# Two-layer modulated transformer trunk: pooling mixer, latent attention, gated feed-forward

A Trainium2 kernel in Tile, and a series of changes to it. Each change is traced through the code, then its result is given.

The kernel keeps the activations of 256 tokens in the tile x and runs two layers on them: a windowed pooling mixer and then latent attention, each followed by a gated feed-forward network over 11 chunks of 512 columns. The weights of the attention and of the feed-forward networks are loaded by sync, split into a high and a low float32r part by act and dve, and multiplied in three matmuls per product on pe into one-bank PSUM tiles of the eight-slot tag ps. The modulation vectors are made by background units, each adding one or two 128-row blocks of a weight matrix; pump, tick and plan place these units between the units of the main work, and their results land in cols or in gate tiles of the one-slot tag gate. Tile derives the waits from the order of the code, so a vector must be produced by a unit that stands before its first reader, and a gate tile must be read to the end before the next one is first written.

## The inputs

The reference program's inputs, by name, type and shape:

~~~text
x: float32 [1, 256, 2048]
c: float32 [1, 2048]
positions: int32 [1, 256]
mod_w: float32 [2, 2048, 12288]
mod_b: float32 [2, 12288]
norm_mix: float32 [2, 2048]
norm_ffn: float32 [2, 2048]
pool_w: float32 [1, 4, 512, 512]
pool_scale: float32 [1, 2048]
kv_mod_w: float32 [2048, 4096]
kv_mod_b: float32 [4096]
kv_in_norm: float32 [2048]
w_dkv: float32 [2048, 512]
kv_norm: float32 [512]
w_uk: float32 [512, 2048]
w_uv: float32 [512, 2048]
w_kr: float32 [2048, 64]
w_dq: float32 [1, 2048, 512]
q_norm: float32 [1, 512]
w_uq: float32 [1, 512, 3072]
w_o: float32 [1, 2048, 2048]
ffn_gate: float32 [2, 2048, 5632]
ffn_up: float32 [2, 2048, 5632]
ffn_down: float32 [2, 5632, 2048]
final_norm: float32 [2048]
~~~

## The kernel

This version passes the check below.

~~~python
from contextlib import ExitStack, nullcontext
import numpy as np
import concourse.bass as bass
import concourse.tile as tile
from concourse import mybir
from concourse._compat import with_exitstack
F32 = mybir.dt.float32
F32R = mybir.dt.float32r
I32 = mybir.dt.int32
AF = mybir.ActivationFunctionType
ALU = mybir.AluOpType
AX = mybir.AxisListType
P = 128
T = 256
NT = T // P
D = 2048
KD = D // P
CH = 512
ND = D // CH
F = 5632
NF = F // CH
H = 16
NOPE = 128
ROPE = 64
HALF = ROPE // 2
QH = NOPE + ROPE
LORA = 512
KL = LORA // P
SCALE = QH ** -0.5
EPS = 1e-6
WINDOWS = (2, 4, 8, 16)
NEG = -1e30
MAGIC = 12582912.0
C_ID = 0
C_MASK = C_ID + P
C_SWAP = C_MASK + P
C_FREQ = C_SWAP + P
C_SIGN = C_FREQ + 1
C_END = C_SIGN + 1
BAND_W = T + P
FFN_STEPS = "p0 p1 t0 p2 t1 p3 t2 p4 p5 d0 t3 t4 p6 t5 d1 p7 t6 p8 t7 p9 t8 d2 p10 t9 t10 d3".split()
BEGUN = 5
GM_PE = (KD - 2, KD - 1)
G0_UNITS, G1_UNITS = 18, 18
LATE, MLA_LATE, WO_LATE = 2, 10, 8
V_C, V_NM, V_NF, V_KVIN, V_KVN, V_QN, V_END = 0, 16, 48, 80, 96, 100, 104
def shape_constants():
    con = np.zeros((P, C_END), np.float32)
    con[:, C_ID:C_ID + P] = np.eye(P, dtype=np.float32)
    q = np.arange(P)
    con[:, C_MASK:C_MASK + P] = np.where(q[None, :] <= q[:, None], 0.0, NEG)
    con[q, C_SWAP + (q ^ HALF)] = 1.0
    freq = (10000.0 ** (-np.arange(0, ROPE, 2, dtype=np.float64) / ROPE)).astype(np.float32)
    con[:, C_FREQ] = freq[q % HALF]
    con[:, C_SIGN] = np.where(q % ROPE < HALF, -1.0, 1.0)
    band = np.zeros((P, len(WINDOWS), BAND_W), np.float32)
    t = np.arange(T)
    for g, w in enumerate(WINDOWS):
        lag = t[None, :] - t[:, None]
        cnt = np.minimum(t + 1, w).astype(np.float32)
        full = np.where((lag >= 0) & (lag < w), np.float32(1.0) / cnt[None, :], np.float32(0.0))
        full = (full - np.eye(T, dtype=np.float32)).astype(np.float32)
        band[:, g, :T] = full[:P]
        band[:, g, T:] = full[P:, P:]
    return con, band.reshape(P, -1)
@with_exitstack
def tile_trunk(ctx: ExitStack, tc: tile.TileContext, a: dict, out: bass.AP):
    nc = tc.nc
    sync, act, dve, pe, pool = nc.sync, nc.scalar, nc.vector, nc.tensor, nc.gpsimd
    const = ctx.enter_context(tc.tile_pool(name="const", bufs=1))
    work = ctx.enter_context(tc.tile_pool(name="work", bufs=1))
    psum = ctx.enter_context(tc.tile_pool(name="psum", bufs=8, space=bass.MemoryType.PSUM))
    n_names = [0]
    def nm(s):
        n_names[0] += 1
        return f"{s}_{n_names[0]}"
    def raw_t(shape, dt=F32):
        return work.tile(shape, dt, tag="raw", bufs=6, name=nm("raw"))
    def hl_t(shape, dt=F32R):
        return work.tile(shape, dt, tag="hl", bufs=6, name=nm("hl"))
    def act_t(shape, dt=F32R):
        return work.tile(shape, dt, tag="act", bufs=8, name=nm("act"))
    def t2k(shape, dt=F32):
        return work.tile(shape, dt, tag="t2k", bufs=7, name=nm("t2k"))
    def small(shape, dt=F32, bufs=4):
        return work.tile(shape, dt, tag="sm", bufs=bufs, name=nm("sm"))
    def ps_t():
        return psum.tile([P, CH], F32, tag="ps", name=nm("ps"))
    con = const.tile([P, C_END], F32, name="con")
    sync.dma_start(con, a["con"])
    ident = con[:, C_ID:C_ID + P]
    mask = con[:, C_MASK:C_MASK + P]
    swap = con[:, C_SWAP:C_SWAP + P]
    ones = const.tile([P, P], F32, name="ones")
    pool.memset(ones, 1.0)
    mhalf = const.tile([P, NT], F32, name="mhalf")
    pool.memset(mhalf, -0.5)
    vrows = t2k([V_END, P])
    sync.dma_start(vrows[V_C:V_C + 16], a["c"].rearrange("b (r q) -> (b r) q", q=P))
    sync.dma_start(vrows[V_NM:V_NM + 32], a["norm_mix"].rearrange("l (r q) -> (l r) q", q=P))
    sync.dma_start(vrows[V_NF:V_NF + 32], a["norm_ffn"].rearrange("l (r q) -> (l r) q", q=P))
    sync.dma_start(vrows[V_KVIN:V_KVIN + 16], a["kv_in_norm"].rearrange("(r q) -> r q", q=P))
    sync.dma_start(vrows[V_KVN:V_KVN + 4], a["kv_norm"].rearrange("(r q) -> r q", q=P))
    sync.dma_start(vrows[V_QN:V_QN + 4], a["q_norm"].rearrange("l (r q) -> (l r) q", q=P))
    vps = ps_t()
    pe.transpose(vps[:, :V_END], vrows, ident[:V_END, :V_END])
    vcol = const.tile([P, V_END], F32, name="vcol")
    dve.tensor_copy(vcol, vps[:, :V_END])
    s_col = const.tile([P, KD], F32, name="s_col")
    act.activation(s_col, vcol[:, V_C:V_C + KD], AF.Silu)
    x = const.tile([P, NT, D], F32, name="x")
    cols = const.tile([P, 10, KD], F32, name="cols")
    class Part:
        def __init__(self, w, b, done):
            self.w, self.b, self.done, self.kt = w, b, done, 0
        def unit(self):
            if self.kt == 0:
                self.acc = work.tile([P, D], F32, tag="acc", bufs=2, name=nm("acc"))
                pool.memset(self.acc, 0.0)
                sync.dma_start(self.acc[0:1, :], self.b)
            r = raw_t([P, D])
            sync.dma_start(r, self.w[self.kt * P:(self.kt + 1) * P, :])
            self.add(r)
            self.kt += 1
            if self.kt == KD:
                self.done(self.acc)
        def add(self, r):
            dve.scalar_tensor_tensor(out=self.acc, in0=r, scalar=s_col[:, self.kt:self.kt + 1],
                                     in1=self.acc, op0=ALU.mult, op1=ALU.add)
    class SharedPart(Part):
        def add(self, r):
            if self.kt == 0:
                self.banks = [ps_t() for _ in range(ND)]
            if self.kt not in GM_PE:
                super().add(r)
                return
            if self.kt == KD - 2:
                for j in range(ND):
                    pe.matmul(self.banks[j], lhsT=ones, rhs=self.acc[:, j * CH:(j + 1) * CH],
                              start=GM_PE[0] == KD - 2, stop=False)
            rep = t2k([P, P])
            act.activation(rep, ones, AF.Copy, scale=s_col[:, self.kt:self.kt + 1])
            for j in range(ND):
                pe.matmul(self.banks[j], lhsT=rep, rhs=r[:, j * CH:(j + 1) * CH], start=self.kt == GM_PE[0] < KD - 2,
                          stop=self.kt == KD - 1)
    class BlockPart:
        def __init__(self, w, b, col, done, shared):
            self.w, self.b, self.col, self.done, self.shared, self.kt = w, b, col, done, shared, 0
            self.banks = None
        def unit(self):
            pick = slice(self.col, self.col + CH)
            if self.kt == 0:
                self.acc = work.tile([P, 2, CH], F32, tag="acc", bufs=2, name=nm("acc"))
                pool.memset(self.acc, 0.0)
                sync.dma_start(self.acc[0:1], self.b.rearrange("o (i n) -> o i n", i=2)[:, :, pick])
                if self.shared:
                    self.banks = [ps_t() for _ in range(2)]
            r = raw_t([P, 2, 2, CH])
            rows = self.w[self.kt * P:(self.kt + 2) * P, :].rearrange("(k p) (i n) -> p k i n", p=P, i=2)
            for k in range(2):
                sync.dma_start(r[:, k], rows[:, k, :, pick])
            for k in range(2):
                s_ = s_col[:, self.kt + k:self.kt + k + 1]
                if self.shared and k == 1:
                    for i in range(2):
                        pe.matmul(self.banks[i][0:1, :], lhsT=s_, rhs=r[:, k, i, :], start=self.kt == 0,
                                  stop=self.kt == KD - 2)
                else:
                    dve.scalar_tensor_tensor(out=self.acc, in0=r[:, k], scalar=s_, in1=self.acc,
                                             op0=ALU.mult, op1=ALU.add)
            self.kt += 2
            if self.kt == KD:
                self.done(self.acc, self.banks)
    def to_cols(fin):
        def done(acc):
            pt = ps_t()
            for j in range(KD):
                pe.matmul(pt[:, j:j + 1], lhsT=acc[:, j * P:(j + 1) * P], rhs=ones[:, 0:1], start=True, stop=True)
            fin(pt[:, :KD])
        return done
    def shift_to(i):
        return to_cols(lambda pt: dve.tensor_copy(cols[:, i, :], pt))
    def scale_to(i, g):
        return to_cols(lambda pt: dve.scalar_tensor_tensor(
            out=cols[:, i, :], in0=pt, scalar=1.0, in1=vcol[:, g:g + KD], op0=ALU.add, op1=ALU.mult))
    gates = {}
    def gate_to(name):
        def done(acc):
            g = work.tile([P, D], F32, tag="gate", bufs=1, name=nm("gate"))
            for j in range(ND):
                pt = ps_t()
                js = slice(j * CH, (j + 1) * CH)
                pe.matmul(pt, lhsT=ones, rhs=acc[:, js], start=True, stop=True)
                act.activation(g[:, js], pt, AF.Copy)
            gates[name] = g
        return done
    def mod_part(l, i, done):
        cs = slice(i * D, (i + 1) * D)
        return Part(a["mod_w"][l][:, cs], a["mod_b"][l:l + 1, cs], done)
    def kv_part(i, done):
        cs = slice(i * D, (i + 1) * D)
        return Part(a["kv_mod_w"][:, cs], a["kv_mod_b"][None, cs], done)
    C_SM0, C_AM0, C_SF0, C_AF0, C_SKV, C_AKV, C_SM1, C_AM1, C_SF1, C_AF1 = range(10)
    background = []
    def push(part, units=KD):
        background.extend([part] * units)
    def pump(n):
        for _ in range(min(n, len(background))):
            background.pop(0).unit()
    rate, credit, goal = [0.0], [0.0], [10 ** 6]
    def tick():
        credit[0] += rate[0]
        while credit[0] >= 1.0:
            credit[0] -= 1.0
            if len(background) > goal[0]:
                pump(1)
    def plan(left, units):
        pump(len(background) - goal[0])
        goal[0], credit[0] = left, 0.0
        rate[0] = (len(background) - left) / units if units else 0.0
    def split(r, shape):
        tick()
        hi, lo = hl_t(shape), hl_t(shape)
        with tc.high_priority(offset=100):
            act.activation(hi, r, AF.Copy)
        with tc.high_priority(offset=100):
            dve.tensor_tensor(out=lo, in0=r, in1=hi.bitcast(F32), op=ALU.subtract)
        return hi, lo
    early = {}
    def w_unit(src):
        if repr(src) in early:
            return early.pop(repr(src))
        shape = [P, KL, src.shape[1]]
        r = raw_t(shape)
        sync.dma_start(r, src.rearrange("(k p) n -> p k n", p=P))
        return split(r, shape)
    def w_early(src):
        early[repr(src)] = w_unit(src)
    def mm3(dst, sh, sl, wh, wl, first, last):
        pe.matmul(dst, lhsT=sh, rhs=wl, start=first, stop=False)
        pe.matmul(dst, lhsT=sh, rhs=wh, start=False, stop=False)
        pe.matmul(dst, lhsT=sl, rhs=wh, start=False, stop=last)
    def proj_unit(banks, t_, hi, lo, first, last):
        order = [(k, tok) for k in range(KL) for tok in range(NT)]
        if last:
            order.sort(key=lambda o: o[1])
        for k, tok in order:
            ts_ = slice(tok * P, (tok + 1) * P)
            mm3(banks[tok], t_[:, 0, k, ts_], t_[:, 1, k, ts_], hi[:, k, :], lo[:, k, :],
                first and k == 0, last and k == KL - 1)
    def proj(src, tiles):
        banks = [ps_t() for _ in range(NT)]
        for u in range(len(tiles)):
            hi, lo = w_unit(src[u * CH:(u + 1) * CH, :])
            proj_unit(banks, tiles[u], hi, lo, u == 0, u == len(tiles) - 1)
        return banks
    ssq = [None]
    def stat_start():
        ssq[0] = work.tile([P, NT, ND], F32, tag="ssq", bufs=2, name=nm("ssq"))
    def stat_piece(tok, j):
        junk = work.tile([P, CH], mybir.dt.bfloat16, tag="junk", bufs=1, name=nm("junk"))
        act.activation(junk, x[:, tok, j * CH:(j + 1) * CH], AF.Square, accum_out=ssq[0][:, tok, j:j + 1])
    def rsqrt_mean(dst, ss, n):
        v = small([P, NT])
        dve.tensor_scalar(out=v, in0=ss, scalar1=1.0 / n, scalar2=EPS, op0=ALU.mult, op1=ALU.add)
        pool.tensor_tensor(out=dst, in0=v, in1=mhalf, op=ALU.pow)
    def stat_finish():
        with tc.high_priority(offset=2000):
            ss = small([P, NT])
            dve.tensor_reduce(out=ss, in_=ssq[0], axis=AX.X, op=ALU.add)
            rstd = work.tile([P, NT], F32, tag="rstd", bufs=2, name=nm("rstd"))
            rsqrt_mean(rstd, ss, D)
        return rstd
    def scaled(rstd, j):
        pieces = []
        for tok in range(NT):
            xr = t2k([P, CH])
            dve.tensor_scalar(out=xr, in0=x[:, tok, j * CH:(j + 1) * CH], scalar1=rstd[:, tok:tok + 1], scalar2=None,
                              op0=ALU.mult)
            pieces.append(xr)
        return pieces
    def diagonals(rstd):
        dg = t2k([P, NT, P])
        for tok in range(NT):
          with urgent():
            dve.tensor_scalar(out=dg[:, tok, :], in0=ident, scalar1=rstd[:, tok:tok + 1], scalar2=None, op0=ALU.mult)
        return dg
    def modulated(dg, j, targets):
        with urgent() if j == 0 else nullcontext():
            return modulated_(dg, j, targets)
    def modulated_(dg, j, targets):
        tiles = [act_t([P, 2, KL, T]) for _ in targets]
        for h2 in range(2):
            pt = ps_t().rearrange("p (k t) -> p k t", k=2)
            for kk in range(2):
                for tok in range(NT):
                    d0 = j * CH + (2 * h2 + kk) * P
                    pe.matmul(pt[:, kk, tok * P:(tok + 1) * P], lhsT=x[:, tok, d0:d0 + P], rhs=dg[:, tok, :],
                              start=True, stop=True)
            for (ca, cb), t_ in zip(targets, tiles):
                for kk in range(2):
                    k = 2 * h2 + kk
                    scale, bias = (cols[:, i, j * KL + k:j * KL + k + 1] for i in (ca, cb))
                    full = t2k([P, T])
                    act.activation(full, pt[:, kk, :], AF.Identity, scale=scale, bias=bias)
                    act.activation(t_[:, 0, k, :], full, AF.Copy)
                    dve.tensor_tensor(out=t_[:, 1, k, :], in0=full, in1=t_[:, 0, k, :].bitcast(F32), op=ALU.subtract)
        return tiles
    def urgent():
        return tc.high_priority(offset=2000)
    def add_gated(bank, g, tok, j, stat):
        with urgent() if stat else nullcontext():
            add_gated_(bank, g, tok, j, stat)
    def add_gated_(bank, g, tok, j, stat):
        js = slice(j * CH, (j + 1) * CH)
        t_ = t2k([P, CH])
        dve.tensor_tensor(out=t_, in0=bank, in1=g[:, js], op=ALU.mult)
        dve.tensor_tensor(out=x[:, tok, js], in0=x[:, tok, js], in1=t_, op=ALU.add)
        if stat:
            stat_piece(tok, j)
    GATE, UP = range(2)
    def ffn_weights(l):
        return a["ffn_gate"][l], a["ffn_up"][l], a["ffn_down"][l]
    class Begun:
        def __init__(self, w, c, held):
            self.w, self.c, self.held, self.part = w[:, c * CH:(c + 1) * CH], c, held, None
        def block(self, j, t_):
            if not self.held or j == 0:
                self.banks = [ps_t() for _ in range(NT)]
            hi, lo = w_unit(self.w[j * CH:(j + 1) * CH, :])
            ends = not self.held
            proj_unit(self.banks, t_, hi, lo, ends or j == 0, ends or j == ND - 1)
            if not self.held:
                for tok in range(NT):
                    if j == 0:
                        act.activation(self.part[:, tok, :], self.banks[tok], AF.Copy)
                    else:
                        dve.tensor_tensor(out=self.part[:, tok, :], in0=self.banks[tok], in1=self.part[:, tok, :],
                                          op=ALU.add)
        def result(self):
            return [self.banks[tok] if self.held else self.part[:, tok, :] for tok in range(NT)]
    def begin(l, chunks, held):
        begun = {}
        for c in chunks:
            begun[c] = [Begun(w, c, c in held) for w in ffn_weights(l)[:2]]
            if c not in held:
                both = act_t([P, 2, NT, CH], F32)
                for i in range(2):
                    begun[c][i].part = both[:, i]
        return begun
    def ffn(l, hT, gate_name, begun, after_gate, then, last_piece=None):
        wd = ffn_weights(l)[2]
        mids, nat, groups = {}, {}, [[0, 1, 2], [3, 4, 5], [6, 7, 8], [9, 10]]
        group_end = {g[-1]: g for g in groups}
        def project(c, which):
            if c in begun:
                begun[c][which].block(ND - 1, hT[ND - 1])
                return begun[c][which].result()
            return proj(ffn_weights(l)[which][:, c * CH:(c + 1) * CH], hT)
        def transposed(c):
            m = act_t([P, 2, KL, T])
            for tok in range(NT):
                pt = ps_t()
                for f in range(KL):
                    pe.transpose(pt[:, f * P:(f + 1) * P], nat[c][tok][:, f * P:(f + 1) * P], ident)
                v = pt.rearrange("p (f t) -> p f t", f=KL)
                ts_ = slice(tok * P, (tok + 1) * P)
                act.activation(m[:, 0, :, ts_], v, AF.Copy)
                dve.tensor_tensor(out=m[:, 1, :, ts_], in0=v, in1=m[:, 0, :, ts_].bitcast(F32), op=ALU.subtract)
            mids[c] = m
        def down(i):
            g = groups[i]
            if i == 0:
                plan(*after_gate)
            last = g[-1] == NF - 1
            if last:
                stat_start()
            for j in range(ND):
                js = slice(j * CH, (j + 1) * CH)
                banks = [ps_t() for _ in range(NT)]
                for c in g:
                    hi, lo = w_unit(wd[c * CH:(c + 1) * CH, js])
                    proj_unit(banks, mids[c], hi, lo, c == g[0], c == g[-1])
                if last and j == ND - 1:
                    then()
                for tok in range(NT):
                    add_gated(banks[tok], gates[gate_name], tok, j, last)
                    if last and last_piece:
                        last_piece(tok, j)
        def project_chunk(c):
            gb = project(c, GATE)
            nat[c] = []
            for tok in range(NT):
                sg = t2k([P, CH])
                act.activation(sg, gb[tok], AF.Silu)
                nat[c].append(sg)
            ub = project(c, UP)
            for tok in range(NT):
                dve.tensor_tensor(out=nat[c][tok], in0=ub[tok], in1=nat[c][tok], op=ALU.mult)
        for step in FFN_STEPS:
            {"p": project_chunk, "t": transposed, "d": down}[step[0]](int(step[1:]))
        return stat_finish()
    cos_t = const.tile([P, T], F32, name="cos_t")
    sin_t = const.tile([P, T], F32, name="sin_t")
    def rope_tables():
        pos_i = t2k([P, T], I32)
        sync.dma_start(pos_i, a["positions"][0:1, :].to_broadcast([P, T]))
        ang = t2k([P, T])
        dve.tensor_copy(ang, pos_i)
        dve.tensor_scalar(out=ang, in0=ang, scalar1=con[:, C_FREQ:C_FREQ + 1], scalar2=None, op0=ALU.mult)
        two_pi = 2.0 * np.pi
        parts, rest = [], two_pi
        for bits in (4, 11, 19):
            c_ = float(np.floor(rest * 2.0 ** bits) / 2.0 ** bits)
            parts.append(c_)
            rest -= c_
        parts.append(float(rest))
        kk = t2k([P, T])
        for unit in (65536.0, 1.0):
            dve.tensor_scalar(out=kk, in0=ang, scalar1=1.0 / (two_pi * unit), scalar2=MAGIC, op0=ALU.mult, op1=ALU.add)
            dve.tensor_scalar(out=kk, in0=kk, scalar1=MAGIC, scalar2=None, op0=ALU.subtract)
            for c_ in parts:
                dve.scalar_tensor_tensor(out=ang, in0=kk, scalar=-c_ * unit, in1=ang, op0=ALU.mult, op1=ALU.add)
        angc = t2k([P, T])
        dve.tensor_scalar(out=angc, in0=ang, scalar1=float(np.pi / 2), scalar2=None, op0=ALU.add)
        dve.tensor_scalar(out=kk, in0=angc, scalar1=float(np.pi), scalar2=-two_pi, op0=ALU.is_gt, op1=ALU.mult)
        dve.tensor_tensor(out=angc, in0=angc, in1=kk, op=ALU.add)
        for t_ in (ang, angc):
            dve.tensor_scalar(out=t_, in0=t_, scalar1=3.1415925, scalar2=-3.1415925, op0=ALU.min, op1=ALU.max)
        act.activation(cos_t, angc, AF.Sin)
        act.activation(sin_t, ang, AF.Sin)
        dve.tensor_scalar(out=sin_t, in0=sin_t, scalar1=con[:, C_SIGN:C_SIGN + 1], scalar2=None, op0=ALU.mult)
    def rope_start(bank):
        t_ = t2k([P, 2, T])
        act.activation(t_[:, 0, :], bank, AF.Copy)
        return t_
    def rope_end(t_, dsts):
        pt = ps_t()
        pe.matmul(pt[:, :T], lhsT=swap, rhs=t_[:, 0, :], start=True, stop=True)
        dve.tensor_tensor(out=t_[:, 1, :], in0=pt[:, :T], in1=sin_t, op=ALU.mult)
        dve.tensor_tensor(out=t_[:, 0, :], in0=t_[:, 0, :], in1=cos_t, op=ALU.mult)
        for rows, dst in dsts:
            dve.tensor_tensor(out=dst, in0=t_[rows, 0, :], in1=t_[rows, 1, :], op=ALU.add)
    for tok in range(NT):
        sync.dma_start(x[:, tok, :], a["x"][0, tok * P:(tok + 1) * P, :])
    band = hl_t([P, len(WINDOWS), BAND_W], F32)
    sync.dma_start(band, a["band"].rearrange("p (g n) -> p g n", g=len(WINDOWS)))
    psc = hl_t([P, D], F32)
    stat_start()
    for tok in range(NT):
        for j in range(ND):
            stat_piece(tok, j)
    rstd = stat_finish()
    push(mod_part(0, 0, shift_to(C_SM0)))
    push(mod_part(0, 1, scale_to(C_AM0, V_NM)))
    pump(KD)
    flat = hl_t([P, len(WINDOWS), T], F32)
    pooled = [act_t([P, 2, KL, T], F32) for _ in range(2)]
    for g in range(ND):
        pieces = scaled(rstd, g)
        pt = ps_t()
        pe.matmul(pt[:, :T], lhsT=ones, rhs=band[:, g, :T], start=True, stop=False)
        pe.matmul(pt[:, P:T], lhsT=ones, rhs=band[:, g, T:], start=False, stop=True)
        act.activation(flat[:, g, :], pt[:, :T], AF.Copy)
        for h2 in range(2):
            pt = ps_t().rearrange("p (k t) -> p k t", k=2)
            for i in range(2):
                ks = slice((2 * h2 + i) * P, (2 * h2 + i + 1) * P)
                pe.matmul(pt[:, i, :], lhsT=pieces[0][:, ks], rhs=band[:, g, :T], start=True, stop=False)
                pe.matmul(pt[:, i, P:T], lhsT=pieces[1][:, ks], rhs=band[:, g, T:], start=False, stop=True)
            act.activation(pooled[g // 2][:, g % 2, 2 * h2:2 * h2 + 2, :], pt, AF.Copy)
    ps_row = t2k([P, CH])
    for j in range(ND):
        sync.dma_start(ps_row[j * 32:j * 32 + 1, :], a["pool_scale"][0:1, j * CH:(j + 1) * CH])
    for j in range(ND):
        pt = ps_t()
        pe.matmul(pt, lhsT=ones[j * 32:j * 32 + 1, :], rhs=ps_row[j * 32:j * 32 + 1, :], start=True, stop=True)
        act.activation(psc[:, j * CH:(j + 1) * CH], pt, AF.Copy)
    rope_tables()
    pump(KD)
    wp = []
    for g in range(ND):
        wp.append(act_t([P, KL, CH], F32))
        sync.dma_start(wp[g], a["pool_w"][0, g].rearrange("(k p) n -> p k n", p=P))
    cs = slice(2 * D, 3 * D)
    gm = SharedPart(a["mod_w"][0][:, cs], a["mod_b"][0:1, cs], None)
    def gm_done(acc):
        g = work.tile([P, D], F32, tag="gate", bufs=1, name=nm("gate"))
        for j in range(ND):
            js = slice(j * CH, (j + 1) * CH)
            dve.tensor_tensor(out=g[:, js], in0=gm.banks[j], in1=psc[:, js], op=ALU.mult)
        gates["pool"] = g
    gm.done = gm_done
    push(gm)
    y = [act_t([P, D], F32) for _ in range(NT)]
    for g in range(ND):
        d_ = pooled[g // 2][:, g % 2]
        for k in range(KL):
            kt = g * KL + k
            sh = t2k([P, T])
            act.activation(sh, flat[:, g, :], AF.Copy, scale=cols[:, C_SM0, kt:kt + 1])
            dve.scalar_tensor_tensor(out=d_[:, k, :], in0=d_[:, k, :], scalar=cols[:, C_AM0, kt:kt + 1], in1=sh,
                                     op0=ALU.mult, op1=ALU.add)
        for tok in range(NT):
            pt = ps_t()
            for k in range(KL):
                pe.matmul(pt, lhsT=d_[:, k, tok * P:(tok + 1) * P], rhs=wp[g][:, k, :], start=k == 0, stop=k == KL - 1)
            act.activation(y[tok][:, g * CH:(g + 1) * CH], pt, AF.Copy)
        pump(KD // ND)
    stat_start()
    for g in range(ND):
        for tok in range(NT):
            add_gated(y[tok][:, g * CH:(g + 1) * CH], gates["pool"], tok, g, True)
    rstd = stat_finish()
    def sf_block(l, j, cshift, cscale, shared=False):
        def done(acc, banks):
            pt = ps_t()
            rows = []
            if banks:
                for bank in banks:
                    rows.append(t2k([P, CH]))
                    act.activation(rows[-1][0:1, :], bank[0:1, :], AF.Copy)
            for i in range(2):
                for k in range(KL):
                    dst, ks = pt[:, i * KL + k:i * KL + k + 1], slice(k * P, (k + 1) * P)
                    pe.matmul(dst, lhsT=acc[:, i, ks], rhs=ones[:, 0:1], start=True, stop=not rows)
                    if rows:
                        pe.matmul(dst, lhsT=rows[i][0:1, ks], rhs=ones[0:1, 0:1], start=False, stop=True)
            js = slice(j * KL, (j + 1) * KL)
            g0 = V_NF + l * KD + j * KL
            dve.tensor_copy(cols[:, cshift, js], pt[:, :KL])
            dve.scalar_tensor_tensor(out=cols[:, cscale, js], in0=pt[:, KL:2 * KL], scalar=1.0,
                                     in1=vcol[:, g0:g0 + KL], op0=ALU.add, op1=ALU.mult)
        cs = slice(3 * D, 5 * D)
        return BlockPart(a["mod_w"][l][:, cs], a["mod_b"][l:l + 1, cs], j * CH, done, shared)
    def start_ffn(l, rstd, cshift, cscale, late):
        dg = diagonals(rstd)
        begun = begin(l, range(BEGUN), (0,))
        hT = []
        for j in range(ND):
            hT += modulated(dg, j, [(cscale, cshift)])
            if j < ND - 1:
                todo = KD // 2 if j + 1 >= ND - late else 0
                for n, (c, which) in enumerate((c, w) for c in begun for w in (GATE, UP)):
                    begun[c][which].block(j, hT[j])
                    if todo:
                        pump(1)
                        todo -= 1
                pump(todo)
        return hT, begun
    for j in range(ND):
        push(sf_block(0, j, C_SF0, C_AF0, j == 0), KD // 2)
    pump(KD // 2)
    push(mod_part(0, 5, gate_to("ffn0")))
    push(kv_part(0, shift_to(C_SKV)))
    push(kv_part(1, scale_to(C_AKV, V_KVIN)))
    push(mod_part(1, 0, shift_to(C_SM1)))
    push(mod_part(1, 1, scale_to(C_AM1, V_NM + KD)))
    push(mod_part(1, 2, gate_to("mla")))
    for j in range(ND):
        push(sf_block(1, j, C_SF1, C_AF1), KD // 2)
    push(mod_part(1, 5, gate_to("ffn1")))
    n_ffn1, n_blocks, n_mix = KD, KD // 2, KD
    n_late = n_ffn1 + LATE * n_blocks
    n_all = n_ffn1 + ND * n_blocks + n_mix
    hT, begun = start_ffn(0, rstd, C_SF0, C_AF0, ND - 1)
    plan(n_all + 4 * KD, G0_UNITS)
    def then_attention():
        plan(n_all + MLA_LATE, 0)
        for j in range(2):
            w_early(a["w_dkv"][j * CH:(j + 1) * CH, :])
    rstd = ffn(0, hT, "ffn0", begun, (n_all + MLA_LATE, 82), then_attention)
    plan(n_all, 8)
    dg = diagonals(rstd)
    hkv = [modulated(dg, j, [(C_AKV, C_SKV)])[0] for j in range(ND)]
    wkr = raw_t([P, KD, ROPE])
    sync.dma_start(wkr, a["w_kr"].rearrange("(k p) n -> p k n", p=P))
    wkr_h, wkr_l = hl_t([P, KD, 2, ROPE]), hl_t([P, KD, 2, ROPE])
    for i in range(2):
        act.activation(wkr_h[:, :, i, :], wkr, AF.Copy)
        dve.tensor_tensor(out=wkr_l[:, :, i, :], in0=wkr, in1=wkr_h[:, :, i, :].bitcast(F32), op=ALU.subtract)
    ckv = proj(a["w_dkv"], hkv)
    krb = ps_t()
    for k in range(KD):
        th, tl = (hkv[k // KL][:, i, k % KL, :] for i in range(2))
        wh, wl = (w[:, k].rearrange("p i n -> p (i n)") for w in (wkr_h, wkr_l))
        pe.matmul(krb[:, :T], lhsT=wl, rhs=th, start=k == 0, stop=False)
        pe.matmul(krb[:, :T], lhsT=wh, rhs=th, start=False, stop=False)
        pe.matmul(krb[:, :T], lhsT=wh, rhs=tl, start=False, stop=k == KD - 1)
    kr_t = rope_start(krb[:, :T])
    def latent(banks, g):
        ss = small([P, NT])
        for tok in range(NT):
            junk = work.tile([P, CH], mybir.dt.bfloat16, tag="junk", bufs=1, name=nm("junk"))
            act.activation(junk, banks[tok], AF.Square, accum_out=ss[:, tok:tok + 1])
        r = small([P, NT])
        rsqrt_mean(r, ss, LORA)
        t_ = act_t([P, 2, KL, T])
        nat = []
        for tok in range(NT):
            n_ = t2k([P, CH])
            dve.tensor_scalar(out=n_, in0=banks[tok], scalar1=r[:, tok:tok + 1], scalar2=None, op0=ALU.mult)
            nat.append(n_)
        for h2 in range(2):
            pt = ps_t().rearrange("p (k t) -> p k t", k=2)
            for kk in range(2):
                for tok in range(NT):
                    pe.transpose(pt[:, kk, tok * P:(tok + 1) * P],
                                 nat[tok][:, (2 * h2 + kk) * P:(2 * h2 + kk + 1) * P], ident)
            for kk in range(2):
                k = 2 * h2 + kk
                gcol = vcol[:, g + k:g + k + 1]
                act.activation(t_[:, 0, k, :], pt[:, kk, :], AF.Copy, scale=gcol)
                dve.scalar_tensor_tensor(out=t_[:, 1, k, :], in0=pt[:, kk, :], scalar=gcol,
                                         in1=t_[:, 0, k, :].bitcast(F32), op0=ALU.mult, op1=ALU.subtract)
        return t_
    ckvT = latent(ckv, V_KVN)
    KG = 4
    def keys_values(g):
        mem = act_t([P, 2 * KG * T], F32)
        kT = mem[:, :KG * T].rearrange("p (h t) -> p h t", h=KG)
        v = mem[:, KG * T:].rearrange("p (t n) -> p t n", t=NT)
        gs = slice(g * KG * P, (g + 1) * KG * P)
        hi, lo = w_unit(a["w_uk"][:, gs])
        head_T(kT, KG, lambda h, k: hi[:, k, h * P:(h + 1) * P], lambda h, k: lo[:, k, h * P:(h + 1) * P], ckvT)
        vb = proj(a["w_uv"][:, gs], [ckvT])
        for tok in range(NT):
            act.activation(v[:, tok, :], vb[tok], AF.Copy)
        return kT, v
    def head_T(dst, n, wh, wl, t_):
        for h0 in range(0, n, 2):
            pt = ps_t().rearrange("p (h t) -> p h t", h=2)
            for h in range(2):
                for k in range(KL):
                    pe.matmul(pt[:, h, :], lhsT=wl(h0 + h, k), rhs=t_[:, 0, k, :], start=k == 0, stop=False)
                    pe.matmul(pt[:, h, :], lhsT=wh(h0 + h, k), rhs=t_[:, 0, k, :], start=False, stop=False)
                    pe.matmul(pt[:, h, :], lhsT=wh(h0 + h, k), rhs=t_[:, 1, k, :], start=False, stop=k == KL - 1)
            act.activation(dst[:, h0:h0 + 2, :], pt, AF.Copy)
    kv = [keys_values(g) for g in range(H // KG - 1)]
    krT = const.tile([P, 2, T], F32, name="krT")
    pool.memset(krT, 0.0)
    rope_end(kr_t, [(slice(0, ROPE), krT[0:ROPE, 0, :]), (slice(ROPE, P), krT[ROPE:P, 1, :])])
    plan(n_all - n_mix - WO_LATE, 14)
    hmx = [modulated(dg, j, [(C_AM1, C_SM1)])[0] for j in range(ND)]
    cq = proj(a["w_dq"][0], hmx)
    kv.append(keys_values(H // KG - 1))
    cqT = latent(cq, V_QN)
    HG = 2
    w_uq = a["w_uq"][0]
    class Heads:
        pass
    def project_heads(g):
        o = Heads()
        n = HG * T
        if g % 2 == 0:
            q_mem[0] = act_t([P, 2, n + T], F32)
        mem = q_mem[0][:, g % 2, :]
        o.qT = mem[:, :n].rearrange("p (h t) -> p h t", h=HG)
        o.qrT = mem[:, n:]
        kT, v = kv[g * HG // KG]
        h0 = g * HG % KG
        o.kT, o.v = kT[:, h0:h0 + HG, :], v[:, :, h0 * P:(h0 + HG) * P]
        rq = raw_t([P, KL, HG * QH])
        sync.dma_start(rq, w_uq[:, g * HG * QH:(g + 1) * HG * QH].rearrange("(k p) n -> p k n", p=P))
        tick()
        q_h, q_l = ([t_[:, :KL * HG * NOPE].rearrange("p (k h n) -> p k h n", k=KL, h=HG),
                     t_[:, KL * HG * NOPE:].rearrange("p (k h n) -> p k h n", k=KL, h=HG)]
                    for t_ in (hl_t([P, KL * HG * QH]), hl_t([P, KL * HG * QH])))
        src = rq.rearrange("p k (h n) -> p k h n", h=HG)
        with tc.high_priority(offset=100):
            for i, ns in ((1, slice(NOPE, QH)), (0, slice(0, NOPE))):
                act.activation(q_h[i], src[:, :, :, ns], AF.Copy)
                dve.tensor_tensor(out=q_l[i], in0=src[:, :, :, ns], in1=q_h[i].bitcast(F32), op=ALU.subtract)
        qb = ps_t()
        for k in range(KL):
            wh, wl = (w[1][:, k].rearrange("p h n -> p (h n)") for w in (q_h, q_l))
            pe.matmul(qb[:, :T], lhsT=wl, rhs=cqT[:, 0, k, :], start=k == 0, stop=False)
            pe.matmul(qb[:, :T], lhsT=wh, rhs=cqT[:, 0, k, :], start=False, stop=False)
            pe.matmul(qb[:, :T], lhsT=wh, rhs=cqT[:, 1, k, :], start=False, stop=k == KL - 1)
        t_ = rope_start(qb[:, :T])
        head_T(o.qT, HG, lambda h, k: q_h[0][:, k, h, :], lambda h, k: q_l[0][:, k, h, :], cqT)
        def finish():
            rope_end(t_, [(slice(0, P), o.qrT)])
        o.finish = finish
        return o
    def probabilities(o, h):
        sp = ps_t()
        kTh, qTh = o.kT[:, h, :], o.qT[:, h, :]
        kr, qr = krT[:, h, :], o.qrT
        pe.matmul(sp[:, 0:P], lhsT=qTh[:, 0:P], rhs=kTh[:, 0:P], start=True, stop=False)
        pe.matmul(sp[:, 0:P], lhsT=qr[:, 0:P], rhs=kr[:, 0:P], start=False, stop=True)
        pe.matmul(sp[:, P:3 * P], lhsT=qTh[:, P:T], rhs=kTh, start=True, stop=False)
        pe.matmul(sp[:, P:3 * P], lhsT=qr[:, P:T], rhs=kr, start=False, stop=True)
        s_ = t2k([P, 3, P])
        act.activation(s_[:, 1, :], sp[:, P:2 * P], AF.Copy, scale=SCALE)
        for b in (0, 2):
            dve.scalar_tensor_tensor(out=s_[:, b, :], in0=sp[:, b * P:(b + 1) * P], scalar=SCALE, in1=mask,
                                     op0=ALU.mult, op1=ALU.add)
        nmx = small([P, 3])
        dve.tensor_reduce(out=nmx, in_=s_, axis=AX.X, op=ALU.max, negate=True)
        dve.tensor_tensor(out=nmx[:, 1:2], in0=nmx[:, 1:2], in1=nmx[:, 2:3], op=ALU.min)
        ls = small([P, NT])
        act.activation(s_[:, 0, :], s_[:, 0, :], AF.Exp, bias=nmx[:, 0:1], accum_out=ls[:, 0:1])
        act.activation(s_[:, 1:3, :], s_[:, 1:3, :], AF.Exp, bias=nmx[:, 1:2], accum_out=ls[:, 1:2])
        rl = small([P, NT])
        dve.reciprocal(rl, ls)
        act.activation(s_[:, 0, :], s_[:, 0, :], AF.Copy, scale=rl[:, 0:1])
        dve.tensor_scalar(out=s_[:, 1:3, :], in0=s_[:, 1:3, :], scalar1=rl[:, 1:2], scalar2=None, op0=ALU.mult)
        return s_
    def turned(s_):
        pp = ps_t()
        for b in range(3):
            pe.transpose(pp[:, b * P:(b + 1) * P], s_[:, b, :], ident)
        pT = t2k([P, 3 * P])
        act.activation(pT, pp[:, :3 * P], AF.Copy)
        return pT
    def weighted(o, pT, ob, h):
        hs = slice(h * P, (h + 1) * P)
        pe.matmul(ob[:, h, :], lhsT=o.v[:, 0, hs], rhs=pT[:, 0:T], start=True, stop=False)
        pe.matmul(ob[:, h, P:T], lhsT=o.v[:, 1, hs], rhs=pT[:, T:3 * P], start=False, stop=True)
    q_mem = [None]
    oT = []
    def output(g, o, probs):
        if g % 2 == 0:
            oT.append(act_t([P, 2, KL, T]))
        ob = ps_t().rearrange("p (h t) -> p h t", h=HG)
        for h in range(HG):
            weighted(o, probs[h], ob, h)
        hs = slice((g % 2) * HG, (g % 2 + 1) * HG)
        act.activation(oT[-1][:, 0, hs, :], ob, AF.Copy)
        dve.tensor_tensor(out=oT[-1][:, 1, hs, :], in0=ob, in1=oT[-1][:, 0, hs, :].bitcast(F32), op=ALU.subtract)
    pairs = H // HG
    heads = [project_heads(g) for g in range(2)]
    for o in heads:
        o.finish()
    late = None
    for g in range(pairs + 1):
        if g < pairs:
            probs = [probabilities(heads[g], h) for h in range(HG)]
        if late:
            turn = [turned(s_) for s_ in late]
        if g + 2 < pairs:
            heads.append(project_heads(g + 2))
        if late:
            output(g - 1, heads[g - 1], turn)
        if g + 2 < pairs:
            heads[-1].finish()
        late = probs
    plan(n_late, 14)
    stat_start()
    for j in range(ND):
        ob = proj(a["w_o"][0][:, j * CH:(j + 1) * CH], oT)
        if j == ND - 2:
            plan(n_late, 0)
        if j == ND - 1:
            for w in ffn_weights(1)[:2]:
                w_early(w[0:CH, 0:CH])
        for tok in range(NT):
            add_gated(ob[tok], gates["mla"], tok, j, True)
    rstd = stat_finish()
    hT, begun = start_ffn(1, rstd, C_SF1, C_AF1, LATE)
    plan(0, G1_UNITS)
    fn = act_t([P, D], F32)
    ends = []
    def last_piece(tok, j):
        js = slice(j * CH, (j + 1) * CH)
        if not ends:
            ends.extend(act_t([P, D], F32) for _ in range(NT))
            sync.dma_start(fn, a["final_norm"][None, :].to_broadcast([P, D]))
        dve.tensor_tensor(out=ends[tok][:, js], in0=x[:, tok, js], in1=fn[:, js], op=ALU.mult)
    rstd = ffn(1, hT, "ffn1", begun, (0, 0), lambda: None, last_piece)
    for tok in range(NT):
        for half in range(2):
            hs = slice(half * D // 2, (half + 1) * D // 2)
            r_ = rstd[:, tok:tok + 1]
            if half == 0:
                act.activation(ends[tok][:, hs], ends[tok][:, hs], AF.Copy, scale=r_)
            else:
                dve.tensor_scalar(out=ends[tok][:, hs], in0=ends[tok][:, hs], scalar1=r_, scalar2=None, op0=ALU.mult)
            sync.dma_start(out[0, tok * P:(tok + 1) * P, hs], ends[tok][:, hs])
_INS = ["x", "c", "positions", "mod_w", "mod_b", "norm_mix", "norm_ffn", "pool_w", "pool_scale", "kv_mod_w", "kv_mod_b",
        "kv_in_norm", "w_dkv", "kv_norm", "w_uk", "w_uv", "w_kr", "w_dq", "q_norm", "w_uq", "w_o", "ffn_gate", "ffn_up",
        "ffn_down", "final_norm"]
def kernel(**inputs):
    import concourse.bacc as bacc
    from concourse.bass_utils import run_bass_kernel_spmd
    nc = bacc.Bacc("TRN2", target_bir_lowering=False, num_devices=1, dynamic_dma_scratch_size=1024)
    con, band = shape_constants()
    arrays, aps = {}, {}
    for name, v in [(n, inputs[n]) for n in _INS] + [("con", con), ("band", band)]:
        v = np.ascontiguousarray(v)
        arrays[f"in_{name}_dram"] = v
        aps[name] = nc.dram_tensor(f"in_{name}_dram", v.shape, mybir.dt.from_np(v.dtype), kind="ExternalInput").ap()
    out = nc.dram_tensor("out_0_dram", (1, T, D), F32, kind="ExternalOutput").ap()
    with tile.TileContext(nc) as tc:
        tile_trunk(tc, aps, out)
    r = run_bass_kernel_spmd(nc, [arrays], core_ids=[0])
    return r.results[0]["out_0_dram"]
~~~

## The check

Each version is built for the chip and then run in the instruction-level simulator with its race detector on. The run must end, and the outputs must be finite and agree with the reference within bounds. A version can fail by a data race (a PSUM bank conflict among them), a semaphore race, a deadlock, NaN or inf, wrong values, a read of memory that it has not written, or a refusal by the build. The simulator fills memory that was never written with NaN and refuses most reads of bytes that still belong to an earlier tile. Tile gives a tile its slot at its first write; tiles of one tag take their slots in the order in which the code first writes them, while other ready work may be reordered; a deadlock over slots is found when the kernel is built.

## Change 1, to the kernel above

~~~diff
--- before.py
+++ after.py
@@ -136,12 +136,11 @@
                 return
             if self.kt == KD - 2:
                 for j in range(ND):
-                    pe.matmul(self.banks[j], lhsT=ones, rhs=self.acc[:, j * CH:(j + 1) * CH],
-                              start=GM_PE[0] == KD - 2, stop=False)
+                    pe.matmul(self.banks[j], lhsT=ones, rhs=self.acc[:, j * CH:(j + 1) * CH], start=False, stop=False)
             rep = t2k([P, P])
             act.activation(rep, ones, AF.Copy, scale=s_col[:, self.kt:self.kt + 1])
             for j in range(ND):
-                pe.matmul(self.banks[j], lhsT=rep, rhs=r[:, j * CH:(j + 1) * CH], start=self.kt == GM_PE[0] < KD - 2,
+                pe.matmul(self.banks[j], lhsT=rep, rhs=r[:, j * CH:(j + 1) * CH], start=self.kt == GM_PE[0],
                           stop=self.kt == KD - 1)
     class BlockPart:
         def __init__(self, w, b, col, done, shared):
~~~

The ones matmul over self.acc now always has start=False, and the rep matmul has start=True when self.kt equals GM_PE[0]. Two things are to be checked: whether the ones matmul, the first into each self.banks[j], meets a bank whose earlier contents cannot enter the sum, and whether its result is still there after the rep matmul at kt == KD - 2.

`self.banks` is made at `self.kt == 0`, but a tile takes its slot at its first write, and that is the ones matmul at `self.kt == 14`, in the pump after `g == 3`. The `ps` tiles first written just before are the eight `pt` tiles of the pool loop, two per `g`, each filled over 512 columns by matmuls; the tag has eight slots. A bank therefore lands in a slot that an earlier `pt` filled, with its status bits set. The Trainium skill's page "PSUM — Partial Sum Buffer" states that a matmul without the start flag adds where the bit is set. The ones matmul for `j` 0 thus reads an old product as its addend, and the simulator refuses a read of an earlier tile's bytes.

The second place is a second fault: the rep matmul has `start=True` at 14 == 14 and overwrites the product of `self.acc`. It stands after all four ones matmuls on `pe`, whose matmuls complete in program order, so the foreign read is met first.

Verdict: it reads memory that it has not written, or goes out of bounds.

Result: the version read memory that it had not written, or went out of bounds.

~~~text
RuntimeError: Attempt to read data for psum tensor ps_99_419 (id: 22) accessed memory that's potentially conflicting with
  - ps_95_402 (line 88, id: 20)
~~~

## Change 2, to the kernel above

~~~diff
--- before.py
+++ after.py
@@ -40,7 +40,7 @@
 BAND_W = T + P
 FFN_STEPS = "p0 p1 t0 p2 t1 p3 t2 p4 p5 d0 t3 t4 p6 t5 d1 p7 t6 p8 t7 p9 t8 d2 p10 t9 t10 d3".split()
 BEGUN = 5
-GM_PE = (KD - 2, KD - 1)
+GM_PE = (3, 8, KD - 2, KD - 1)
 G0_UNITS, G1_UNITS = 18, 18
 LATE, MLA_LATE, WO_LATE = 2, 10, 8
 V_C, V_NM, V_NF, V_KVIN, V_KVN, V_QN, V_END = 0, 16, 48, 80, 96, 100, 104
@@ -136,12 +136,11 @@
                 return
             if self.kt == KD - 2:
                 for j in range(ND):
-                    pe.matmul(self.banks[j], lhsT=ones, rhs=self.acc[:, j * CH:(j + 1) * CH],
-                              start=GM_PE[0] == KD - 2, stop=False)
+                    pe.matmul(self.banks[j], lhsT=ones, rhs=self.acc[:, j * CH:(j + 1) * CH], start=False, stop=False)
             rep = t2k([P, P])
             act.activation(rep, ones, AF.Copy, scale=s_col[:, self.kt:self.kt + 1])
             for j in range(ND):
-                pe.matmul(self.banks[j], lhsT=rep, rhs=r[:, j * CH:(j + 1) * CH], start=self.kt == GM_PE[0] < KD - 2,
+                pe.matmul(self.banks[j], lhsT=rep, rhs=r[:, j * CH:(j + 1) * CH], start=self.kt == GM_PE[0],
                           stop=self.kt == KD - 1)
     class BlockPart:
         def __init__(self, w, b, col, done, shared):
@@ -469,6 +468,12 @@
                 pe.matmul(pt[:, i, :], lhsT=pieces[0][:, ks], rhs=band[:, g, :T], start=True, stop=False)
                 pe.matmul(pt[:, i, P:T], lhsT=pieces[1][:, ks], rhs=band[:, g, T:], start=False, stop=True)
             act.activation(pooled[g // 2][:, g % 2, 2 * h2:2 * h2 + 2, :], pt, AF.Copy)
+    rope_tables()
+    pump(KD)
+    wp = []
+    for g in range(ND):
+        wp.append(act_t([P, KL, CH], F32))
+        sync.dma_start(wp[g], a["pool_w"][0, g].rearrange("(k p) n -> p k n", p=P))
     ps_row = t2k([P, CH])
     for j in range(ND):
         sync.dma_start(ps_row[j * 32:j * 32 + 1, :], a["pool_scale"][0:1, j * CH:(j + 1) * CH])
@@ -476,12 +481,6 @@
         pt = ps_t()
         pe.matmul(pt, lhsT=ones[j * 32:j * 32 + 1, :], rhs=ps_row[j * 32:j * 32 + 1, :], start=True, stop=True)
         act.activation(psc[:, j * CH:(j + 1) * CH], pt, AF.Copy)
-    rope_tables()
-    pump(KD)
-    wp = []
-    for g in range(ND):
-        wp.append(act_t([P, KL, CH], F32))
-        sync.dma_start(wp[g], a["pool_w"][0, g].rearrange("(k p) n -> p k n", p=P))
     cs = slice(2 * D, 3 * D)
     gm = SharedPart(a["mod_w"][0][:, cs], a["mod_b"][0:1, cs], None)
     def gm_done(acc):
~~~

GM_PE gains rows 3 and 8, the start flags are simplified to match, and rope_tables, pump(KD) and the wp loads move before the ps_row block. Two things are to be checked: whether each self.banks[j] is started once, at kt == 3, and keeps its sum through the ones matmul, and whether psc is completely written before gm_done reads it.

`add` sends rows 3, 8, 14 and 15 to `pe` and the other twelve to `super().add(r)`. The rep matmul has `start=self.kt == GM_PE[0]`, True at 3 alone, and no earlier matmul writes the banks, because the ones matmul needs `self.kt == KD - 2`. At 14 the ones matmul has `start=False` and adds the sum of `self.acc` onto rows 3 and 8; rows 14 and 15 follow, and `stop` is True at 15. Each bank has one start. It is a `ps` tile of its own, so the `pt` tiles of `g` 1 to 3 take the four other slots and clear nothing in it.

`ps_row` receives four rows at partitions 0, 32, 64 and 96, and four matmuls and activations fill `psc` in pieces of 512, 4 × 512 = 2048 columns. This block still stands before `push(gm)`, and `gm_done` runs in the sixteenth unit, in the pump after `g == 3`. The `wp` loads take four `act` slots; with two `pooled` and two `y` tiles that is eight of eight.

Verdict: it passes the check.

Result: the version passed the check.

## Change 3, on top of change 2

~~~diff
--- before.py
+++ after.py
@@ -206,7 +206,7 @@
     def pump(n):
         for _ in range(min(n, len(background))):
             background.pop(0).unit()
-    rate, credit, goal = [0.0], [0.0], [10 ** 6]
+    rate, credit, goal = [0.0], [0.0], [0]
     def tick():
         credit[0] += rate[0]
         while credit[0] >= 1.0:
~~~

The initial value of goal changes from 10 ** 6 to 0. Two things are to be checked: whether the first plan call, after start_ffn(0, ...), pumps only background units that may run at that point, and whether every tile of the one-slot tag gate is read by its add_gated calls before gate_to first writes the next one.

`plan` begins with `pump(len(background) - goal[0])`. After `start_ffn(0, ...)` the queue holds six parts of 16 units, four blocks of 8 and one part of 16: 144. With `goal[0]` at 0 the first `plan` pumps all 144, `gate_to("mla")` included, ahead of every step of `ffn(0, ...)`.

The only `gate` slot then belongs to the ffn0 gate, whose readers are the `add_gated` calls in `down`, later in the code. `gate_to("mla")` fills four `pt` tiles, and its `act.activation(g[:, js], pt, AF.Copy)` waits for that slot. Four more `ps` slots hold the GATE and UP banks of chunk 0, so eight of eight are taken. The `pt` of the first layer-1 block waits for one, and the banks of `down(0)` come behind it in tag order. Chunk 0's banks end only in `project_chunk(0)`, which needs a `raw` tile: the first two layer-1 blocks keep both `acc` slots, the third waits for one, and its loads fill the six `raw` slots. No `add_gated` runs, so the circle is closed.

Verdict: it deadlocks.

Result: the version deadlocked.

~~~text
DeadlockException: Deadlock detected!
Tile gate_491_2361 (needed by I-2364, InstActivation from kernel.py::193) is waiting for a slot of tag 'gate' of pool 'work' (bufs=1); all of that tag's slots are held by gate_397_2021.
Tile acc_516_2482 (needed by I-2483, InstMemset from kernel.py::153) is waiting for a slot of tag 'acc' of pool 'work' (bufs=2); all of that tag's slots are held by acc_496_2374, acc_506_2428.
Tile ps_505_2417 (needed by I-2418, InstMatmult from kernel.py::525) is waiting for a slot of tag 'ps' of pool 'psum' (bufs=8); all of that tag's slots are held by ps_187_727, ps_188_728, ps_194_767, ps_195_768, ps_492_2362, ps_493_2365, ps_494_2368, ps_495_2371.
[cut]
~~~

## Change 4, on top of change 2

~~~diff
--- before.py
+++ after.py
@@ -41,8 +41,9 @@
 FFN_STEPS = "p0 p1 t0 p2 t1 p3 t2 p4 p5 d0 t3 t4 p6 t5 d1 p7 t6 p8 t7 p9 t8 d2 p10 t9 t10 d3".split()
 BEGUN = 5
 GM_PE = (3, 8, KD - 2, KD - 1)
-G0_UNITS, G1_UNITS = 18, 18
-LATE, MLA_LATE, WO_LATE = 2, 10, 8
+R_FFN0, R_MLA, R_FFN1 = 0.8, 0.6, 1.0
+R_G0, R_G1 = 0, 0
+LATE, MLA_LATE = 2, 16
 V_C, V_NM, V_NF, V_KVIN, V_KVN, V_QN, V_END = 0, 16, 48, 80, 96, 100, 104
 def shape_constants():
     con = np.zeros((P, C_END), np.float32)
@@ -206,17 +207,14 @@
     def pump(n):
         for _ in range(min(n, len(background))):
             background.pop(0).unit()
-    rate, credit, goal = [0.0], [0.0], [10 ** 6]
+    def pump_to(left):
+        pump(len(background) - left)
+    rate, credit = [0.0], [0.0]
     def tick():
         credit[0] += rate[0]
         while credit[0] >= 1.0:
             credit[0] -= 1.0
-            if len(background) > goal[0]:
-                pump(1)
-    def plan(left, units):
-        pump(len(background) - goal[0])
-        goal[0], credit[0] = left, 0.0
-        rate[0] = (len(background) - left) / units if units else 0.0
+            pump(1)
     def split(r, shape):
         tick()
         hi, lo = hl_t(shape), hl_t(shape)
@@ -347,7 +345,7 @@
                 for i in range(2):
                     begun[c][i].part = both[:, i]
         return begun
-    def ffn(l, hT, gate_name, begun, after_gate, then, last_piece=None):
+    def ffn(l, hT, gate_name, begun, then, last_piece=None):
         wd = ffn_weights(l)[2]
         mids, nat, groups = {}, {}, [[0, 1, 2], [3, 4, 5], [6, 7, 8], [9, 10]]
         group_end = {g[-1]: g for g in groups}
@@ -367,10 +365,9 @@
                 act.activation(m[:, 0, :, ts_], v, AF.Copy)
                 dve.tensor_tensor(out=m[:, 1, :, ts_], in0=v, in1=m[:, 0, :, ts_].bitcast(F32), op=ALU.subtract)
             mids[c] = m
-        def down(i):
-            g = groups[i]
-            if i == 0:
-                plan(*after_gate)
+        def down(g):
+            while gate_name not in gates:
+                pump(1)
             last = g[-1] == NF - 1
             if last:
                 stat_start()
@@ -397,7 +394,7 @@
             for tok in range(NT):
                 dve.tensor_tensor(out=nat[c][tok], in0=ub[tok], in1=nat[c][tok], op=ALU.mult)
         for step in FFN_STEPS:
-            {"p": project_chunk, "t": transposed, "d": down}[step[0]](int(step[1:]))
+            {"p": project_chunk, "t": transposed, "d": lambda i: down(groups[i])}[step[0]](int(step[1:]))
         return stat_finish()
     cos_t = const.tile([P, T], F32, name="cos_t")
     sin_t = const.tile([P, T], F32, name="sin_t")
@@ -559,17 +556,17 @@
     for j in range(ND):
         push(sf_block(1, j, C_SF1, C_AF1), KD // 2)
     push(mod_part(1, 5, gate_to("ffn1")))
-    n_ffn1, n_blocks, n_mix = KD, KD // 2, KD
-    n_late = n_ffn1 + LATE * n_blocks
-    n_all = n_ffn1 + ND * n_blocks + n_mix
+    L1_MLA, L1_FFN = KD + 2 * KD + KD, LATE * (KD // 2) + KD
     hT, begun = start_ffn(0, rstd, C_SF0, C_AF0, ND - 1)
-    plan(n_all + 4 * KD, G0_UNITS)
+    rate[0] = R_FFN0
+    pump(R_G0)
     def then_attention():
-        plan(n_all + MLA_LATE, 0)
+        pump_to(L1_MLA + MLA_LATE)
+        rate[0] = 0.0
         for j in range(2):
             w_early(a["w_dkv"][j * CH:(j + 1) * CH, :])
-    rstd = ffn(0, hT, "ffn0", begun, (n_all + MLA_LATE, 82), then_attention)
-    plan(n_all, 8)
+    rstd = ffn(0, hT, "ffn0", begun, then_attention)
+    rate[0] = R_MLA
     dg = diagonals(rstd)
     hkv = [modulated(dg, j, [(C_AKV, C_SKV)])[0] for j in range(ND)]
     wkr = raw_t([P, KD, ROPE])
@@ -639,7 +636,7 @@
     krT = const.tile([P, 2, T], F32, name="krT")
     pool.memset(krT, 0.0)
     rope_end(kr_t, [(slice(0, ROPE), krT[0:ROPE, 0, :]), (slice(ROPE, P), krT[ROPE:P, 1, :])])
-    plan(n_all - n_mix - WO_LATE, 14)
+    pump_to(L1_MLA)
     hmx = [modulated(dg, j, [(C_AM1, C_SM1)])[0] for j in range(ND)]
     cq = proj(a["w_dq"][0], hmx)
     kv.append(keys_values(H // KG - 1))
@@ -745,12 +742,13 @@
         if g + 2 < pairs:
             heads[-1].finish()
         late = probs
-    plan(n_late, 14)
+    pump_to(min(len(background), 4 * (KD // 2) + KD))
     stat_start()
     for j in range(ND):
         ob = proj(a["w_o"][0][:, j * CH:(j + 1) * CH], oT)
         if j == ND - 2:
-            plan(n_late, 0)
+            rate[0] = 0.0
+            pump_to(L1_FFN)
         if j == ND - 1:
             for w in ffn_weights(1)[:2]:
                 w_early(w[0:CH, 0:CH])
@@ -758,7 +756,8 @@
             add_gated(ob[tok], gates["mla"], tok, j, True)
     rstd = stat_finish()
     hT, begun = start_ffn(1, rstd, C_SF1, C_AF1, LATE)
-    plan(0, G1_UNITS)
+    rate[0] = R_FFN1
+    pump(R_G1)
     fn = act_t([P, D], F32)
     ends = []
     def last_piece(tok, j):
@@ -767,7 +766,7 @@
             ends.extend(act_t([P, D], F32) for _ in range(NT))
             sync.dma_start(fn, a["final_norm"][None, :].to_broadcast([P, D]))
         dve.tensor_tensor(out=ends[tok][:, js], in0=x[:, tok, js], in1=fn[:, js], op=ALU.mult)
-    rstd = ffn(1, hT, "ffn1", begun, (0, 0), lambda: None, last_piece)
+    rstd = ffn(1, hT, "ffn1", begun, lambda: None, last_piece)
     for tok in range(NT):
         for half in range(2):
             hs = slice(half * D // 2, (half + 1) * D // 2)
~~~

The plan function with its goal is replaced by fixed tick rates, pump_to, and a loop in down that pumps until its gate exists. Two things are to be checked: whether every cols row and gates entry is produced before its first reader, and whether ticks without a goal keep each new gate tile's first write after the last add_gated read of the previous one.

After `start_ffn(0, ...)` 144 units are queued. Steps p0 to p5 have 18 ticks at 0.8, which run 14; `while gate_name not in gates` pumps two more and `gates["ffn0"]` exists, 128 left. The other steps have 40 + 44 = 84 ticks, which with 0.4 credit run 67: 61 left. `C_SKV`, `C_AKV`, `C_SM1` and `C_AM1` are complete at 64, before `hkv` and `hmx`. Then 22 ticks at 0.6 run 13, so 48 remain and `gates["mla"]` exists. `pump_to(L1_FFN)` leaves 32, with two layer-1 blocks done, and `start_ffn(1, ...)` pumps blocks 2 and 3 ahead of their `modulated` calls.

A gate tile is first written in the sixteenth unit of its part. At `then_attention` `mod_part(1, 2, ...)` has run 3 of 16 and the rate becomes 0, so the last ffn0 reads precede the mla gate. The `w_o` loop takes the queue from 48 to 32. The units of `mod_part(1, 5, ...)` are its last 16 and run after the last mla `add_gated`.

Verdict: it passes the check.

Result: the version passed the check.

## Change 5, to the kernel above

~~~diff
--- before.py
+++ after.py
@@ -519,10 +519,12 @@
             if banks:
                 for bank in banks:
                     rows.append(t2k([P, CH]))
-                    act.activation(rows[-1][0:1, :], bank[0:1, :], AF.Copy)
-            for i in range(2):
-                for k in range(KL):
-                    dst, ks = pt[:, i * KL + k:i * KL + k + 1], slice(k * P, (k + 1) * P)
+                    dve.tensor_copy(rows[-1][0:1, :], bank[0:1, :])
+            g0 = V_NF + l * KD + j * KL
+            for k in range(KL):
+                ks = slice(k * P, (k + 1) * P)
+                for i in range(2):
+                    dst = pt[:, 2 * k + i:2 * k + i + 1]
                     pe.matmul(dst, lhsT=acc[:, i, ks], rhs=ones[:, 0:1], start=True, stop=not rows)
                     if rows:
                         pe.matmul(dst, lhsT=rows[i][0:1, ks], rhs=ones[0:1, 0:1], start=False, stop=True)
~~~

In sf_block the bank rows are copied by dve, and the matmul loops are reordered with dst at column 2 * k + i of pt. Two things are to be checked: whether pt[:, :KL] holds the shift columns and pt[:, KL:2 * KL] the scale columns when they are read, and whether each start=True matmul leaves the finished columns of pt intact.

`dst` is `pt[:, 2 * k + i:2 * k + i + 1]`, where `i` 0 is the shift and `i` 1 the scale, and `KL` is 4. Columns 0 to 7 therefore hold shift 0, scale 0, shift 1, scale 1, shift 2, scale 2, shift 3, scale 3. The readers still split at `KL`. `dve.tensor_copy(cols[:, cshift, js], pt[:, :KL])` takes shift 0, scale 0, shift 1, scale 1, and the scale row takes shift 2, scale 2, shift 3, scale 3 from `pt[:, KL:2 * KL]`. Only columns 0 and 7 are where they belong, six of eight entries per block are wrong, and all eight blocks of both layers go this way. `modulated_` applies them to every input of both feed-forward networks, so the output carries wrong values.

Each column gets its start and, where `rows` exist, its closing matmul before the next column starts. The Trainium skill's page "PSUM — Partial Sum Buffer" states that a start clears bits over the bank and not data, so finished columns stay intact and this place holds.

Verdict: it gives wrong values.

Result: the version gave wrong values.

~~~text
output 0 (1, 256, 2048): relative error 5.573e-01 (under 2e-2 is asked for); farthest at (0, 118, 1423): -20.595043182373047 for 18.922733306884766
~~~
